# A change to a kernel

A Trainium2 kernel in Tile for eight cores. Each change is traced through the code before it is run; then its result is given, and at the end why.

## The inputs

From the reference program:

~~~python
D_MODEL = 1024
BATCH = 1
SEQ = 256
DEPTH = 2
GRID_W = 64
CTX_LEN = 256
N_MIXERS = 2
CHUNK = 128
D_FF = 2816
FFN_RES = 0.5
NORM_EPS = 1e-6
N_MOD = 9
M_HEADS = 8
M_DK = D_MODEL // 16
M_DV = D_MODEL // M_HEADS
M_QK = M_HEADS * M_DK
M_V = M_HEADS * M_DV
CONV_W = 5
M_IN = 2 * M_QK + 2 * M_V + 4 * M_HEADS
M_INIT = -1e30
R_HEADS = 4
R_DK = D_MODEL // R_HEADS
R_DV = 2 * R_DK
R_QK = R_HEADS * R_DK
R_V = R_HEADS * R_DV
R_IN = 2 * R_QK + 2 * R_V
ROPE_BASE = 10000.0
N_A = (DEPTH + 1) // 2
N_B = DEPTH // 2
kernel_name = "hybrid_mlstm_retention_macaron_dit"
F32 = jnp.float32
_drawn_inputs = setup_float32
def setup_float32(seed: int = 0) -> dict:
    key = jax.random.key(0)
    ks = jax.random.split(key, 20)
    nrm = lambda k, shape, s: jax.random.normal(k, shape, F32) * s
    x = nrm(ks[0], (BATCH, SEQ, D_MODEL), 1.0)
    c = nrm(ks[1], (BATCH, D_MODEL), 1.0)
    ctx = nrm(ks[2], (BATCH, CTX_LEN, D_MODEL), 1.0)
    c_ctx = nrm(ks[3], (D_MODEL,), 1.0)
    mod_w = nrm(ks[4], (DEPTH, D_MODEL, N_MOD * D_MODEL), 0.5 * D_MODEL ** -0.5)
    mod_b = nrm(ks[5], (DEPTH, N_MOD * D_MODEL), 0.01)
    norm_g = 1.0 + nrm(ks[6], (DEPTH, 3, D_MODEL), 0.01)
    ffn_w13 = nrm(ks[7], (DEPTH, 2, D_MODEL, 2 * D_FF), D_MODEL ** -0.5)
    ffn_w2 = nrm(ks[8], (DEPTH, 2, D_FF, D_MODEL), D_FF ** -0.5)
    m_w_in = nrm(ks[9], (N_A, D_MODEL, M_IN), D_MODEL ** -0.5)
    f_bias = jnp.linspace(3.0, 6.0, M_HEADS, dtype=F32)
    zero_h = jnp.zeros((M_HEADS,), F32)
    m_gate_b = jnp.concatenate([zero_h, f_bias, zero_h, f_bias]) + nrm(ks[10], (N_A, 4 * M_HEADS), 0.1)
    m_conv_w = nrm(ks[11], (N_A, CONV_W, 2 * M_QK), CONV_W ** -0.5)
    m_norm_g = 1.0 + nrm(ks[12], (N_A, M_V), 0.01)
    m_w_out = nrm(ks[13], (N_A, M_V, D_MODEL), M_V ** -0.5)
    r_w_in = nrm(ks[14], (N_B, D_MODEL, R_IN), D_MODEL ** -0.5)
    decay0 = jnp.log(jnp.exp2(5.0 + jnp.arange(R_HEADS, dtype=F32)) - 1.0)
    r_decay = decay0 + nrm(ks[15], (N_B, 2, R_HEADS), 0.05)
    r_norm_g = 1.0 + nrm(ks[16], (N_B, R_V), 0.01)
    r_w_out = nrm(ks[17], (N_B, R_V, D_MODEL), R_V ** -0.5)
    final_g = 1.0 + nrm(ks[18], (D_MODEL,), 0.01)
    return {"x": x, "c": c, "ctx": ctx, "c_ctx": c_ctx, "mod_w": mod_w, "mod_b": mod_b,
            "norm_g": norm_g, "ffn_w13": ffn_w13, "ffn_w2": ffn_w2, "m_w_in": m_w_in,
            "m_gate_b": m_gate_b, "m_conv_w": m_conv_w, "m_norm_g": m_norm_g, "m_w_out": m_w_out,
            "r_w_in": r_w_in, "r_decay": r_decay, "r_norm_g": r_norm_g, "r_w_out": r_w_out,
            "final_g": final_g}
def setup_float32(seed=0):
    import zlib
    import numpy as np
    out = dict(_drawn_inputs(seed))
    spreads = {}
    factors = {'mod_b': 3.616, 'norm_g': 8.0, 'm_norm_g': 8.0, 'r_norm_g': 8.0, 'final_g': 5.807}
    for name, (base, spread) in spreads.items():
        noise = np.random.default_rng([zlib.crc32(name.encode()), seed]).standard_normal(out[name].shape)
        drawn = base * np.exp(spread * noise) if base else spread * noise
        out[name] = __import__('jax').numpy.asarray(drawn.astype(out[name].dtype))
    for name, factor in factors.items():
        out[name] = (out[name] * factor).astype(out[name].dtype)
    return out
def setup_inputs():
    return {k: jnp.asarray(v).astype(jnp.bfloat16) for k, v in setup_float32(0).items()}
~~~

## The kernel

This version passes the check below. Parts that the changes do not touch are left out, as marked.

~~~python
import ml_dtypes
import numpy as np
from concourse import mybir, bass
BF = mybir.dt.bfloat16
F32 = mybir.dt.float32
I32 = mybir.dt.int32
ACT = mybir.ActivationFunctionType
ALU = mybir.AluOpType
G8 = [list(range(8))]
ALL = ("core_a", "core_b", "hbm")
EPS = 1e-6
NEG = -1e30
RK, RA, RB = 0.37552068, -3.33440307206799, 4.997372734747268
EPS_HI = float(np.float32(EPS).astype(ml_dtypes.bfloat16))
EPS_LO = EPS - EPS_HI
def input_shard_spec():
    return {
        "x": (None, ALL, None),
        "ctx": (None, ALL, None),
        "ffn_w2": (None, None, ALL, None),
        "m_norm_g": (None, ALL),
        "m_w_out": (None, ALL, None),
        "r_norm_g": (None, ALL),
        "r_w_out": (None, ALL, None),
        "r_decay": (None, None, ("core_a", "core_b")),
    }
def _tables():
    inv = 10000.0 ** (-np.arange(64, dtype=np.float64) / 64)
    t = np.arange(256)
    ang = np.concatenate([inv[:, None] * (t // 64)[None, :], inv[:, None] * (t % 64)[None, :]], axis=0)
    rope = np.stack([np.cos(ang), np.sin(ang)], axis=1).astype(np.float32)
    s = np.arange(128)
    fw = s[:, None] <= s[None, :]
    bw = s[:, None] >= s[None, :]
    eye = np.eye(128)
    con = np.stack([eye, fw, bw], axis=1)
    return rope, con.astype(ml_dtypes.bfloat16)
def kernel(tc, ins, outs):
# ... lines 39 to 51 left out
    ]
    from contextlib import ExitStack
    with ExitStack() as st:
        cp, wp, ap, tp, pp = [st.enter_context(p) for p in pools]
        dma = nc.sync.dma_start
        tset = [None]
        def table(i):
            if tset[0] == i:
                return
            tset[0] = i
            nc.scalar.add_instruction(mybir.InstLoadActFuncSet(
                name=nc.get_next_instruction_name(), engine=mybir.EngineType.Activation, act_func_set_id=i))
        def bank(name, n=512, dt=F32, tag="mm", bufs=None):
            if bufs is None:
                return pp.tile([128, n], dt, name=name, tag=tag, bufs=2)
            return pp.tile([128, n], dt, name=name, tag=tag, bufs=bufs)
        sc_raw = cp.tile([128, 2, 8], BF, name="sc_raw")
        nc.scalar.dma_start(out=sc_raw[:, 0, :], in_=ins["c"][0, :].rearrange("(p k) -> p k", k=8))
        nc.scalar.dma_start(out=sc_raw[:, 1, :], in_=ins["c_ctx"][:].rearrange("(p k) -> p k", k=8))
        con = cp.tile([128, 3, 128], BF, name="con")
        dec = cp.tile([128, 2], BF, name="dec")
        tok = cp.tile([64, 1024], BF, name="tok")
        mb6 = cp.tile([6, 384], BF, name="mb6")
        fg8 = cp.tile([8, 128], BF, name="fg8")
        vecs = cp.tile([128, 128], BF, name="vecs")
        nc.scalar.dma_start(out=con[:], in_=con_d[:, :].rearrange("p (a b) -> p a b", a=3))
        nc.scalar.dma_start(out=tok[0:32, :], in_=ins["x"][0, :, :])
        nc.scalar.dma_start(out=tok[32:64, :], in_=ins["ctx"][0, :, :])
        modw = {}
        def load_mod(l, j, gate):
            w = wp.tile([128, 8, 384], BF, name=f"modw{l}{j}", tag="modw", bufs=3)
            modw[l, j] = w
            gate(w[0:1, 0, 0:1])
            dma(out=w[:], in_=ins["mod_w"][l, :, :].rearrange("(p k) n -> p k n", k=8)[:, :, bass.ds(pid * 384 + 3072 * j, 384)])
        w13, w2 = {}, {}
        def load_w13(l, i, a, gate):
            if a == 0:
                w13[l, i] = wp.tile([128, 8, 2, 352], BF, name=f"w13_{l}{i}", tag="w13", bufs=2)
            w = w13[l, i]
            gate(w[0:1, 0, a, 0:1])
            dma(out=w[:, :, a, :], in_=ins["ffn_w13"][l, i, :, :].rearrange("(k p) (a c) -> p k a c", p=128, a=2)[:, :, a, bass.ds(pid * 352, 352)])
        def load_w2(l, i, gate):
            v = wp.tile([128, 3, 1024], BF, name=f"w2_{l}{i}", tag="w2", bufs=3)
            w2[l, i] = v
            gate(v[0:1, 0, 0:1])
            dma(out=v[:, 0:2, :], in_=ins["ffn_w2"][l, i, 0:256, :].rearrange("(m p) n -> p m n", p=128))
            dma(out=v[0:96, 2, :], in_=ins["ffn_w2"][l, i, 256:352, :])
        wi = ins["m_w_in"][0, :, :].rearrange("(k p) n -> p k n", p=128)
        wqk = wp.tile([128, 8, 128], BF, name="wqk")
        wvog = wp.tile([128, 8, 256], BF, name="wvog")
        wg = wp.tile([128, 8, 32], BF, name="wg")
        gb = cp.tile([128, 4], BF, name="gb")
        cw = cp.tile([128, 5], BF, name="cw")
        mng = cp.tile([128, 1], BF, name="mng")
        wmo = wp.tile([128, 1024], BF, name="wmo")
        def load_qk(gate):
            gate(wqk[0:1, 0, 0:1])
            dma(out=wqk[:, :, 0:64], in_=wi[:, :, bass.ds(pid * 64, 64)])
            dma(out=wqk[:, :, 64:128], in_=wi[:, :, bass.ds(pid * 64 + 512, 64)])
            csrc = ins["m_conv_w"][0, :, :].rearrange("j n -> n j")
            dma(out=cw[0:64, :], in_=csrc[bass.ds(pid * 64, 64), :])
            dma(out=cw[64:128, :], in_=csrc[bass.ds(pid * 64 + 512, 64), :])
        def load_vog(gate):
            gate(wvog[0:1, 0, 0:1])
            dma(out=wvog[:, :, 0:128], in_=wi[:, :, bass.ds(pid * 128 + 1024, 128)])
            dma(out=wvog[:, :, 128:256], in_=wi[:, :, bass.ds(pid * 128 + 2048, 128)])
            dma(out=wg[:], in_=wi[:, :, 3072:3104])
            dma(out=gb[:], in_=ins["m_gate_b"][0, :].rearrange("(g h) -> g h", h=8)[:, bass.ds(pid, 1)].rearrange("g h -> (g h)").partition_broadcast(128))
            dma(out=mng[:], in_=ins["m_norm_g"][0, :].rearrange("(p o) -> p o", o=1))
            done.add("vog")
        rope = cp.tile([128, 2, 256], F32, name="rope")
        rng = cp.tile([128, 2], BF, name="rng")
        def load_mo(gate):
            gate(wmo[0:1, 0:1])
            dma(out=wmo[:], in_=ins["m_w_out"][0, :, :])
            dma(out=fg8[:], in_=ins["final_g"][:].rearrange("(c f) -> c f", f=128))
            dma(out=rng[:], in_=ins["r_norm_g"][0, :].rearrange("(e p) -> p e", p=128))
            dma(out=rope[:], in_=rope_d[:, :].rearrange("p (a b) -> p a b", a=2))
        ri = ins["r_w_in"][0, :, :].rearrange("(k p) n -> p k n", p=128)
        head, half = pid // 2, pid % 2
        wrqk = wp.tile([128, 8, 2, 256], BF, name="wrqk")
        wrv = wp.tile([128, 8, 768], BF, name="wrv")
        wro = wp.tile([128, 2, 1024], BF, name="wro")
        def load_rqk(i, gate):
            gate(wrqk[0:1, 0, i, 0:1])
            dma(out=wrqk[:, :, i, :], in_=ri[:, :, bass.ds(head * 256 + 1024 * i, 256)])
        def load_rv(i, gate):
            gate(wrv[0:1, 0, i * 256:i * 256 + 1])
            o = (pid * 256 + 2048, pid * 256 + 2304 - half * 512, pid * 256 + 4096)[i]
            dma(out=wrv[:, :, i * 256:i * 256 + 256], in_=ri[:, :, bass.ds(o, 256)])
        def load_ro(gate):
            gate(wro[0:1, 0, 0:1])
            dma(out=wro[:], in_=ins["r_w_out"][0, :, :].rearrange("(e p) n -> p e n", p=128))
        from functools import partial
        pieces = [
            partial(load_w13, 0, 0, 1), partial(load_w2, 0, 0), partial(load_mod, 0, 1), partial(load_mod, 0, 2), load_qk,
            load_vog, load_mo,
            partial(load_w13, 0, 1, 0), partial(load_w13, 0, 1, 1), partial(load_w2, 0, 1),
            partial(load_mod, 1, 0), partial(load_mod, 1, 1), partial(load_mod, 1, 2),
            partial(load_w13, 1, 0, 0), partial(load_w13, 1, 0, 1), partial(load_w2, 1, 0),
            partial(load_rqk, 1), partial(load_rv, 0), partial(load_rv, 1), partial(load_rqk, 0), partial(load_rv, 2),
            load_ro, partial(load_w13, 1, 1, 0), partial(load_w13, 1, 1, 1), partial(load_w2, 1, 1),
        ]
        loaded = set()
        def hook(n):
            for _ in range(min(n, len(pieces))):
                p = pieces.pop(0)
                p(lambda ap: nc.vector.memset(ap, 0.0))
                loaded.add((p.func.__name__,) + p.args if hasattr(p, "func") else (p.__name__,))
        def need(*key):
            while key not in loaded:
                hook(1)
        free = lambda ap: None
        load_mod(0, 0, free)
        dma(out=mb6[:], in_=ins["mod_b"][:, :].rearrange("l (j n) -> (l j) n", j=3)[:, bass.ds(pid * 384, 384)])
        dma(out=vecs[0:48, :], in_=ins["norm_g"][:, :, :].rearrange("l j (c f) -> (l j c) f", f=128))
        dma(out=dec[:], in_=ins["r_decay"][0, :, 0].partition_broadcast(128))
        load_w13(0, 0, 0, free)
        ident = con[:, 0, :]
        conf = cp.tile([128, 3, 128], F32, name="conf")
        mask = cp.tile([128, 2, 128], F32, name="mask")
        ones_t = cp.tile([128, 128], F32, name="ones_t")
# ... lines 174 to 178 left out
        neg = cp.tile([128, 3, 128], BF, name="neg")
        nc.gpsimd.tensor_scalar(neg[:, 0:2, :], conf[:, 1:3, :], -1.0, None, ALU.mult)
        nc.gpsimd.memset(neg[:, 2, :], -1.0)
        ones_b = cp.tile([128, 128], BF, name="ones_b")
        nc.gpsimd.memset(ones_b[:], 1.0)
        epsm = cp.tile([128, 128], BF, name="epsm")
        nc.gpsimd.memset(epsm[0:64, :], EPS_HI / 64)
        nc.gpsimd.memset(epsm[64:128, :], EPS_LO / 64)
        onesm = cp.tile([128, 128], BF, name="onesm")
        nc.vector.memset(onesm[:], 1.0 / 1024)
        vt = cp.tile([128, 74], F32, name="vt")
        ng = lambda l, j: vt[:, (l * 3 + j) * 8:(l * 3 + j) * 8 + 8]
        modb = vt[:, 56:74]
        sc = cp.tile([128, 2, 8], BF, name="sc")
        def sigmoid(o, e, i):
            nc.scalar.activation(e, i, ACT.Exp, scale=-1.0)
            nc.vector.tensor_scalar(e, e, 1e38, 1.0, ALU.min, ALU.add)
            nc.vector.reciprocal(o, e)
        xT = {}
        def start():
            table(6)
            scf = cp.tile([128, 2, 8], F32, name="scf")
            sigmoid(scf[:], scf[:], sc_raw[:])
            nc.vector.tensor_tensor(sc[:], scf[:], sc_raw[:], ALU.mult)
            tp_ps = bank("tp_ps", 512, BF)
            for ch in range(8):
                nc.tensor.transpose(tp_ps[:, ch * 64:(ch + 1) * 64], tok[:, ch * 128:(ch + 1) * 128], ident[0:64, 0:64])
            tpv = tp_ps[:].rearrange("p (c t) -> p c t", c=8)
            vt_ps = bank("vt_ps", 128, BF, tag="misc")
            g = modulation(0, [0])
            for s, o in (("c", 32), ("x", 0)):
                t = ap.tile([128, 8, 32], F32, name=f"res_{s}", tag=f"res_{s}")
                nc.vector.tensor_copy(t[:], tpv[:, :, o:o + 32])
                xT[s] = t
                sqs[s] = square(t, s, "in" + s)
            for m in range(3):
                nc.tensor.transpose(vt_ps[:, m * 6:m * 6 + 6], mb6[:, m * 128:(m + 1) * 128], ident[0:6, 0:6])
            nc.vector.tensor_copy(vt[:, 56:74].rearrange("p (a m) -> p m a", m=3), vt_ps[:, 0:18].rearrange("p (m a) -> p m a", m=3))
            next(g)
            nc.tensor.transpose(vt_ps[:, 32:80], vecs[0:48, :], ident[0:48, 0:48])
            nc.vector.tensor_copy(vt[:, 0:48], vt_ps[:, 32:80])
            rr["c"] = rms(sqs["c"], "c", "inc")
            decay()
            for _ in g:
                pass
        def start2():
            rr["x"] = rms(sqs["x"], "x", "inx")
            warm(20)
        def allgather(dst, src, stream):
            with tc.collective(replica_groups=G8, shared_outs=[dst[:]], sems=1, stream=stream) as cc:
                (sem,) = cc.sems
                inc = cc.remote_dma_broadcast_einops(dst[:], src[:], remote_sem=sem, repeat="R p f -> S p R f")
                cc.wait_inc(sem, inc, acquire=[dst[:]])
        def alltoall(dst, src, stream):
            with tc.collective(replica_groups=G8, shared_outs=[dst[:]], sems=1, stream=stream) as cc:
                (sem,) = cc.sems
                inc = cc.remote_dma_broadcast_einops(dst[:], src[:], remote_sem=sem, rearrange="R p S f -> S p R f")
                cc.wait_inc(sem, inc, acquire=[dst[:]])
        mods = {}
        def modulation(l, js):
            n = len(js)
            ps = bank(f"mod_ps{l}{js[0]}", 18, tag="misc")
            for a, j in enumerate(js):
                for m in range(3):
                    o = (a * 3 + m) * 2
                    for k in range(8):
                        nc.tensor.matmul(ps[:, o:o + 2], lhsT=modw[l, j][:, k, m * 128:(m + 1) * 128], rhs=sc[:, :, k], start=(k == 0), stop=(k == 7))
            mine = ap.tile([128, n * 6], F32, name=f"mod_mine{l}{js[0]}", tag="modmine")
            b = modb[:, l * 9 + 3 * js[0]:l * 9 + 3 * js[0] + 3 * n]
            nc.vector.tensor_tensor(
                mine[:].rearrange("p (m s) -> p m s", s=2), ps[:, 0:6 * n].rearrange("p (m s) -> p m s", s=2),
                b.unsqueeze(2).to_broadcast([128, 3 * n, 2]), ALU.add)
            full = cp.tile([128, 8, n * 6], F32, name=f"mod{l}{js[0]}")
            allgather(full, mine, "m")
            if l == 0 and js[0] == 0:
                hook(1)
            if l:
                warm(14)
            yield 0.65 * n, 3.0, 0, "mod2" if l else None
            for a, j in enumerate(js):
                if n > 1:
                    fl = cp.tile([128, 24, 2], F32, name=f"modc{l}{j}")
                    nc.vector.tensor_copy(fl[:].rearrange("p (r m) s -> p r (m s)", m=3), full[:, :, a * 6:a * 6 + 6])
                    fv = fl[:]
                else:
                    fv = full[:].rearrange("p r (m s) -> p (r m) s", s=2)
                for si, s in ((1, "c"), (0, "x")):
                    if l == 1 and j == 2 and s == "c":
                        continue
                    v = lambda m: fv[:, m * 8:(m + 1) * 8, si]
                    gs = cp.tile([128, 8], F32, name=f"gs{l}{j}{s}")
                    nc.vector.scalar_tensor_tensor(gs[:], v(1), 1.0, ng(l, j), ALU.add, ALU.mult)
                    gt = cp.tile([128, 8], F32, name=f"gt{l}{j}{s}")
                    nc.gpsimd.tensor_scalar(gt[:], v(2), 1.0 if j == 1 else 0.5, None, ALU.mult)
                    mods[l, j, s] = (gs, v(0), gt)
        bc = lambda v: v.unsqueeze(2).to_broadcast([128, 8, 32])
        def rsqrt(o, i, n, nm, between=()):
            t = tp.tile([128, 32], F32, name=f"rt_{nm}", tag="rsq_t")[:, 0:n]
            q = tp.tile([128, 32], F32, name=f"rq_{nm}", tag="rsq_q")[:, 0:n]
            nc.vector.tensor_scalar(q.bitcast(I32), i.bitcast(I32), -0.5, float(0x5F3759DF), ALU.mult, ALU.add)
            for f in between:
                f()
            nc.vector.tensor_tensor(t, q, i, ALU.mult)
            nc.vector.tensor_tensor(t, t, q, ALU.mult)
            nc.vector.scalar_tensor_tensor(t, t, RA, t, ALU.add, ALU.mult)
            nc.vector.scalar_tensor_tensor(o, t, RB, q, ALU.add, ALU.mult)
        def square(x, s, nm):
            sq = tp.tile([128, 8, 32], BF, name=f"sq_{nm}", tag=f"sq_{s}")
            nc.scalar.activation(sq[:], x[:], ACT.Square)
            return sq
        def rms(sq, s, nm, tail=False):
            ps = bank(f"ss_{nm}", 32, tag="misc")
            nc.tensor.matmul(ps[:, :], lhsT=epsm[:], rhs=ones_b[:, 0:32], start=True, stop=False)
            for ch in range(8):
                nc.tensor.matmul(ps[:, :], lhsT=onesm[:], rhs=sq[:, ch, :], start=False, stop=(ch == 7))
            r = tp.tile([128, 32], F32, name=f"r_{nm}", tag=f"r_{s}")
            if tail:
                nc.scalar.activation(r[:], ps[:, :], ACT.Ln)
                nc.scalar.activation(r[:], r[:], ACT.Exp, scale=-0.5)
            else:
                rsqrt(r[:], ps[:, :], 32, nm)
            return r
        sqs, rr = {}, {}
        xgs = {}
        def scaled(l, j, s):
            xg = tp.tile([128, 8, 32], F32, name=f"xg_n{l}{j}{s}", tag=f"xg_{s}")
            nc.vector.tensor_tensor(xg[:], xT[s][:], bc(mods[l, j, s][0][:]), ALU.mult)
            return xg
        after = {"f00": (0, 1), "m": (0, 2), "f01": (1, 0), "f10": (1, 1), "r": (1, 2)}
        def norm_gather(l, j, s, name=None):
            nm = f"n{l}{j}{s}"
            while (l, j, s) not in mods:
                yield 0, 0.5, 1
            gs, sh, _ = mods[l, j, s]
            x = xT[s]
            xg = xgs.pop(s, None) or scaled(l, j, s)
            tail = s == "x" and l == 1 and j > 0
            r = rr.pop(s, None) or rms(sqs[s], s, nm, tail)
            nc.vector.scalar_tensor_tensor(xg[:], xg[:], 1.0 if tail else RK, r[:].unsqueeze(1).to_broadcast([128, 8, 32]), ALU.mult, ALU.mult)
            h = ap.tile([128, 256], BF, name=f"h_{nm}", tag=f"h_{s}")
            nc.vector.tensor_tensor(h[:].rearrange("p (t c) -> p c t", c=8), xg[:], bc(sh), ALU.add)
            hT = ap.tile([128, 8, 256], BF, name=f"hT_{nm}", tag=f"hT_{s}", bufs=1)
            allgather(hT, h, s)
            if nm == "n12x":
                warm(30)
            if nm == "n00x":
                hook(5)
            if nm in ("n01x", "n02x"):
                hook(2)
            yield 0.25, 6.0, 0, name
            return hT
        def warm(n, tag="mm"):
            ps = bank(f"warm{nc.get_next_instruction_name()}", tag=tag)
            for _ in range(n):
                nc.tensor.matmul(ps[:, 0:256], lhsT=ident, rhs=con[:, 0:2, :], start=True, stop=True)
        def feat(hT, k):
            return hT[:].rearrange("p r (t c) -> p (r t) c", c=8)[:, :, k]
        def project_out(nm, s, gate, ktiles, lhs, rhs):
            src = ap.tile([128, 8, 256], BF, name=f"src_{nm}", tag=f"src_{s}", bufs=1)
            last = len(ktiles) - 1
            dn = [bank(f"dn_{nm}_{c2}", tag="dn" if c2 % 2 == 0 else "mm") for c2 in range(3 if last else 1)]
            def down(c2, a, k):
                ch, kp = c2 * 2 + a, ktiles[k]
                nc.tensor.matmul(dn[c2][:, a * 256:(a + 1) * 256], lhsT=lhs(k, kp, ch), rhs=rhs(k, kp), start=(k == 0), stop=(k == last))
            if last:
                for c2 in range(3):
                    for k in range(last):
                        down(c2, 0, k)
            for c2 in range(4):
                if c2 >= len(dn):
                    dn.append(bank(f"dn_{nm}_{c2}", tag="dn" if c2 % 2 == 0 else "mm"))
                ps = dn[c2]
                for a in range(2):
                    for k in range(last + 1):
                        if not (last and a == 0 and c2 < 3 and k < last):
                            down(c2, a, k)
                o = src[:, :, c2 * 64:(c2 + 1) * 64].rearrange("p s (a t) -> p a s t", a=2)
                i = ps[:].rearrange("p (a s t) -> p a s t", a=2, s=8)
                if c2 % 2 == 0:
                    for a in range(2):
                        nc.scalar.activation(o[:, a], i[:, a], ACT.Copy, scale=gate[:, c2 * 2 + a:c2 * 2 + a + 1])
                else:
                    g = gate[:, c2 * 2:c2 * 2 + 2].unsqueeze(2).unsqueeze(3).to_broadcast([128, 2, 8, 32])
                    nc.vector.tensor_tensor(o, i, g, ALU.mult)
                if c2 < 3 and nm not in ("mc", "mx"):
                    yield 0.27 * len(ktiles), 0, 0
            rec = ap.tile([128, 8, 256], BF, name=f"rec_{nm}", tag=f"hT_{s}", bufs=1)
            alltoall(rec, src, s)
            tail = nm in ("f10x", "rx", "f11x")
            if tail:
                table(6)
            if nm == "mx":
                hook(2)
            if nm in ("mx", "f01x", "f10x"):
                warm(20 if nm == "mx" else 8, "misc")
            yield 0.27 * len(ktiles), 3.7, 1, nm + "sum"
            if nm in ("rx", "f11x"):
                warm(24)
            ps = bank(f"sum_{nm}", 256, tag="misc")
            for r in range(8):
                nc.tensor.matmul(ps[:, :], lhsT=ident, rhs=rec[:, r, :], start=(r == 0), stop=(r == 7))
            t = ap.tile([128, 8, 32], F32, name=f"res_{nm}", tag=f"res_{s}")
            nc.vector.tensor_tensor(t[:], xT[s][:], ps[:, :].rearrange("p (c t) -> p c t", c=8), ALU.add)
            if nm in ("f00c", "f00x"):
                hook(1)
            xT[s] = t
            sqs[s] = square(t, s, nm)
            nxt = (*after.get(nm[:-1], (9, 9)), s)
            if nxt in mods:
                xgs[s] = scaled(*nxt)
            if nm in ("rx", "f11x"):
                warm(8)
            yield 1.05, 1.0, 1, nm + "ng"
        MT = (128, 128, 96)
        def ffn(l, j, i, s):
            nm = f"f{l}{i}{s}"
            hT = yield from norm_gather(l, j, s, f"F{l}{i}{s}")
            need("load_w2", l, i)
            w, v = w13[l, i], w2[l, i]
            table(18)
            hid = ap.tile([128, 3, 256], BF, name=f"hid_{nm}", tag=f"hid_{s}")
            for mt, mp in enumerate(MT):
# ... lines 401 to 409 left out
                sl = tp.tile([128, 256], F32, name=f"sl_{nm}_{mt}", tag="sl")
                nc.scalar.activation(sl[0:mp, :], ps[0:mp, 0:256], ACT.Silu)
                nc.vector.tensor_tensor(hid[0:mp, mt, :], sl[0:mp, :], ps[0:mp, 256:512], ALU.mult)
                if (l, i) == (0, 0):
                    if mt == 1 and s == "x":
                        hook(1)
                elif mt == 0 and nm not in ("f01c", "f11x"):
                    hook(2)
                yield 1.05, 0, 0
            yield from project_out(nm, s, mods[l, j, s][2], MT,
                        lambda k, kp, ch: v[0:kp, k, ch * 128:(ch + 1) * 128], lambda k, kp: hid[0:kp, k, :])
        cwf = cp.tile([128, 5], F32, name="cwf")
        dg = cp.tile([128, 5, 128], BF, name="dg")
        mngf = cp.tile([128, 1], F32, name="mngf")
        def mlstm_consts():
            nc.vector.tensor_copy(cwf[:], cw[:])
            for j in range(5):
                nc.vector.tensor_scalar(dg[:, j, :], ident, cwf[:, j:j + 1], None, ALU.mult)
            nc.vector.tensor_scalar(mngf[:], mng[:], 0.5, None, ALU.mult)
        vaug = cp.tile([128, 4, 130], BF, name="vaug")
        nc.gpsimd.memset(vaug[:], 1.0)
        negr = cp.tile([128, 256], F32, name="negr")
        nc.gpsimd.memset(negr[:], NEG)
        qk = {s: cp.tile([64, 2, 256], BF, name=f"qk_{s}") for s in "cx"}
        raw = {s: cp.tile([128, 260], BF, name=f"raw_{s}") for s in "cx"}
        for s in "cx":
            nc.gpsimd.memset(raw[s][:], 0.0)
        ucol = {s: cp.tile([128, 2, 2], F32, name=f"ucol_{s}") for s in "cx"}
        uctx = cp.tile([128, 2, 2], F32, name="uctx")
        minit = cp.tile([128, 2], F32, name="minit")
        done = set()
        def mlstm(s):
            si = 0 if s == "c" else 1
            nm = f"m{s}"
            if s == "c":
                while "vog" not in done:
                    yield 0, 0.5, 0
                mlstm_consts()
            hT = yield from norm_gather(0, 1, s, s + "G1")
            table(6)
            gps = bank(f"g_{nm}", 64, tag="misc")
            for b in range(2):
                for k in range(8):
                    nc.tensor.matmul(gps[:, b * 32:(b + 1) * 32], lhsT=feat(hT, k)[:, b * 128:(b + 1) * 128], rhs=wg[:, k, :], start=(k == 0), stop=(k == 7))
            gt = ap.tile([128, 2, 4], F32, name=f"gt_{nm}", tag="gt")
            gsel = gps[:].rearrange("p (b g h) -> p b g h", b=2, h=8)[:, :, :, bass.ds(pidv, 1)].rearrange("p b g o -> p b (g o)")
            nc.vector.tensor_tensor(gt[:], gsel, gb[:].unsqueeze(1).to_broadcast([128, 2, 4]), ALU.add)
            hook(1)
            fg = gt[:, :, 1::2]
            ig = gt[:, :, 0::2].rearrange("p b d -> p d b")
            e = tp.tile([128, 2, 2], F32, name=f"e_{nm}", tag="e")
            nc.scalar.activation(e[:], fg, ACT.Abs)
            nc.scalar.activation(e[:], e[:], ACT.Exp, scale=-1.0)
            nc.scalar.activation(e[:], e[:], ACT.Ln, bias=1.0)
            table(0)
            yield 0.9, 0, 0, s + "G2"
            nc.vector.scalar_tensor_tensor(fg, fg, 0.0, e[:], ALU.min, ALU.subtract)
            hi = ap.tile([128, 2, 4], BF, name=f"hi_{nm}", tag="hi")
            lo = ap.tile([128, 2, 4], BF, name=f"lo_{nm}", tag="lo")
            nc.vector.tensor_copy(hi[:], gt[:])
            nc.vector.tensor_tensor(lo[:], gt[:], hi[:], ALU.subtract)
            yield 0, 0, 0, s + "Q"
            ps = bank(f"qk_{nm}")
            for k in range(8):
                nc.tensor.matmul(ps[:, 0:256], lhsT=wqk[:, k, :], rhs=feat(hT, k), start=(k == 0), stop=(k == 7))
            nc.scalar.activation(raw[s][:, 2:258], ps[:, 0:256], ACT.Copy)
            yield 1.05, 0, 0, s + "V0"
            vps = pp.tile([128, 2, 512], F32, name=f"vog_{nm}", tag="big", bufs=1)
            def vo(b):
                for k in range(8):
                    nc.tensor.matmul(vps[:, b, 0:256], lhsT=feat(hT, k)[:, b * 128:(b + 1) * 128], rhs=wvog[:, k, :], start=(k == 0), stop=(k == 7))
            vo(0)
            yield 1.05, 0, 0, s + "U"
            ups = bank(f"u_{nm}")
            for d in range(2):
                for b in range(2):
                    o = ups[:, d * 256 + b * 128:d * 256 + (b + 1) * 128]
                    terms = [(b, 2 * d, ident), (b, 2 * d + 1, neg[:, d, :])]
                    if b == 1 - d:
                        terms.append((1 - b, 2 * d + 1, neg[:, 2, :]))
                    terms = [(v[:, tb, g:g + 1], m) for tb, g, m in terms for v in (hi, lo)]
                    for n, (col, m) in enumerate(terms):
                        nc.tensor.matmul(o, lhsT=col.to_broadcast([128, 128]), rhs=m, start=(n == 0), stop=(n == len(terms) - 1))
            M = ap.tile([128, 2, 256], F32, name=f"M_{nm}", tag="M")
            nc.vector.tensor_tensor_scan(M[:, 0, :], ups[:, 0:256], negr[:], NEG if si == 0 else minit[:, 0:1], ALU.max, ALU.max)
            nc.vector.tensor_tensor_scan(M[:, 1, :][:, ::-1], ups[:, 256:512][:, ::-1], negr[:], NEG if si == 0 else minit[:, 1:2], ALU.max, ALU.max)
            bps = bank(f"b_{nm}", 8, tag="misc")
            for d in range(2):
                for b in range(2):
                    terms = [(tri[d], b)] + ([(ones_b[:], 1 - b)] if b == 1 - d else [])
                    terms = [(m, v[:, tb, 2 * d + 1:2 * d + 2]) for m, tb in terms for v in (hi, lo)]
                    for n, (m, col) in enumerate(terms):
                        nc.tensor.matmul(bps[:, d * 2 + b:d * 2 + b + 1], lhsT=m, rhs=col, start=(n == 0), stop=(n == len(terms) - 1))
            if si == 0:
                terms = [v[:, b, 1::2] for b in range(2) for v in (hi, lo)]
                for n, col in enumerate(terms):
                    nc.tensor.matmul(bps[:, 4:6], lhsT=ones_b[:], rhs=col, start=(n == 0), stop=(n == 3))
            bcol = tp.tile([128, 6], F32, name=f"bcol_{nm}", tag="bcol")
            nc.vector.tensor_copy(bcol[:, 0:6 if si == 0 else 4], bps[:, 0:6 if si == 0 else 4])
            bc4 = bcol[:, 0:4].rearrange("p (d b) -> p d b", d=2)
            nc.vector.tensor_tensor(ucol[s][:], ig, bc4, ALU.subtract)
            if si == 0:
                nc.vector.tensor_tensor(minit[:, 0:1], M[:, 0, 255:256], bcol[:, 4:5], ALU.add)
                nc.vector.tensor_tensor(minit[:, 1:2], M[:, 1, 0:1], bcol[:, 5:6], ALU.add)
                nc.vector.tensor_tensor(uctx[:], ucol[s][:], bcol[:, 4:6].unsqueeze(2).to_broadcast([128, 2, 2]), ALU.add)
            P, W = {}, {}
            keys = [("c", 0), ("c", 1)] + ([("x", 0), ("x", 1)] if si else [])
            for ks, kk in keys:
                W[ks, kk] = tp.tile([128, 2, 256], F32, name=f"W_{nm}_{ks}{kk}", tag=f"W{ks}{kk}", bufs=2 if ks == "c" else 1)
            if si:
                yield 1.6, 0, 0, s + "WC"
                for kk in range(2):
                    for d in range(2):
                        nc.scalar.activation(W["c", kk][:, d, :], M[:, d, :], ACT.Exp, bias=uctx[:, d, kk:kk + 1], scale=-1.0)
                yield 0, 0, 0, s + "MD"
            else:
                yield 1.6, 0, 0, s + "MD"
            md = tp.tile([128, 2, 2, 128], F32, name=f"md_{nm}", tag="md")
            nc.vector.tensor_tensor(md[:], M[:].rearrange("p d (b t) -> p d b t", b=2), mask[:].unsqueeze(2).to_broadcast([128, 2, 2, 128]), ALU.add)
            so = ap.tile([128, 2, 128], F32, name=f"so_{nm}", tag="so")
            def seg_v1():
                vo(1)
                nc.scalar.activation(vaug[:, 2 * si:2 * si + 2, 0:128], vps[:, :, 0:128], ACT.Copy)
                nc.scalar.activation(so[:], vps[:, :, 128:256], ACT.Tanh, scale=0.5)
            def seg_cv():
                cps = bank(f"cv_{nm}")
                for a in range(2):
                    for j in range(5):
                        nc.tensor.matmul(cps[0:64, a * 256:(a + 1) * 256], lhsT=dg[:, j, a * 64:(a + 1) * 64], rhs=raw[s][:, j:j + 256], start=(j == 0), stop=(j == 4))
                sg = tp.tile([64, 512], F32, name=f"sgm_{nm}", tag="sgm", bufs=1)
                nc.scalar.activation(sg[:], cps[0:64, :], ACT.Tanh, scale=0.5)
                nc.vector.scalar_tensor_tensor(qk[s][:].rearrange("p a t -> p (a t)"), sg[:], 1.0, cps[0:64, :], ALU.add, ALU.mult)
            for f in (seg_cv, seg_v1) if si else (seg_v1, seg_cv):
                yield 0 if f is (seg_cv if si else seg_v1) else 1.2, 0, 0, s + ("V1" if f is seg_v1 else "CV")
                f()
            yield 1.3, 0, 0, s + "W"
# ... lines 546 to 560 left out
            cl = tp.tile([128, 2, 2], F32, name=f"cl_{nm}", tag="cl")
            nc.vector.tensor_tensor(cl[:], mcp[:, :].rearrange("p (d b) -> p d b", d=2), bc4, ALU.add)
            nc.scalar.activation(cl[:], cl[:], ACT.Exp, scale=-1.0)
            table(18 if si else 6)
            warm(4, "dn")
            yield 1.0, 0, 0, s + "S"
            for ks, kk in keys:
# ... lines 568 to 570 left out
                Pt = ap.tile([128, 2, 256], BF, name=f"P_{nm}_{ks}{kk}", tag=f"P{ks}{kk}", bufs=2 if ks == "c" else 1)
# ... lines 572 to 577 left out
                P[ks, kk] = Pt
            if si == 0:
                warm(5, "dn")
            yield 0.6, 0, 0, s + "N"
            nps = pp.tile([128, 2, 512], F32, name=f"num_{nm}", tag="big", bufs=1)
            for b in range(2):
                for d in range(2):
                    ks = [q for q in keys if q[0] != s or (q[1] <= b if d == 0 else q[1] >= b)]
                    for n, q in enumerate(ks):
                        nc.tensor.matmul(nps[:, b, d * 256:d * 256 + 129], lhsT=P[q][:, d, b * 128:(b + 1) * 128], rhs=vaug[:, 2 * "cx".index(q[0]) + q[1], 0:129], start=(n == 0), stop=(n == len(ks) - 1))
            if si:
                done.add("num")
            yield 0.8, 0, 0, s + "H1"
            nv = nps[:].rearrange("p b (d e) -> p b d e", d=2)
            clv = cl[:].rearrange("p d b -> p b d")
            rd = tp.tile([128, 2, 2], F32, name=f"rd_{nm}", tag="rd")
# ... lines 594 to 597 left out
            hs = [tp.tile([128, 128], F32, name=f"hs_{nm}{b}", tag=f"hs{b}") for b in range(2)]
            st6 = tp.tile([128, 2, 6], F32, name=f"st_{nm}", tag="st6")
            mvr = tp.tile([128, 2, 2], F32, name=f"mv_{nm}", tag="mvr")
            rs = tp.tile([128, 2], F32, name=f"rs_{nm}", tag="rs")
            y = tp.tile([128, 2, 128], BF, name=f"y_{nm}", tag="ym")
# ... lines 603 to 612 left out
            yield 0, 0, 0, s + "H3"
            rsqrt(rs[:], rs[:], 2, nm, [partial(nc.vector.scalar_tensor_tensor, hs[b][:], hs[b][:], mvr[:, b, 0:1], so[:, b, :], ALU.subtract, ALU.mult) for b in range(2)])
            for b in range(2):
                nc.vector.tensor_scalar(y[:, b, :], hs[b][:], rs[:, b:b + 1], RK, ALU.mult, ALU.mult)
            yield 0, 0, 0, s + "T"
            yT = ap.tile([128, 256], BF, name=f"yT_{nm}", tag="yT")
# ... lines 619 to 621 left out
            nc.vector.tensor_scalar(yT[:], tps[:, :], mngf[:, 0:1], None, ALU.mult)
            if si:
                warm(8, "dn")
            yield 0.25, 0.3, 1, s + "D"
            yield from project_out(nm, s, mods[0, 1, s][2], (128,),
                        lambda k, kp, ch: wmo[:, ch * 128:(ch + 1) * 128], lambda k, kp: yT[:, :])
        rngf = cp.tile([128, 2], F32, name="rngf")
        vr = cp.tile([128, 4, 512], BF, name="vr")
        krT = cp.tile([128, 2, 512], BF, name="krT")
        D = cp.tile([128, 4, 256], F32, name="D")
        lg = cp.tile([128, 2], F32, name="lg")
        lnk = cp.tile([128, 1], F32, name="lnk")
        nc.gpsimd.memset(lnk[:], float(np.log(0.0625)))
        Db = ap.tile([128, 4, 256], F32, name="E", tag="src_x", bufs=1)
        def decay_tables():
            kw = dict(allow_small_or_imprecise_dtypes=True)
            for kb in range(4):
                for n, t in enumerate((D, Db)):
                    base = (256 - 128 * kb) if n == 0 else (256 + 128 * kb if kb < 2 else 128 * (kb - 2))
                    sg = 1 if n == 0 else -1
                    nc.gpsimd.iota(t[:, kb, :], pattern=[[sg, 256]], base=base, channel_multiplier=-sg, **kw)
                    if kb >= 2:
                        nc.gpsimd.affine_select(t[:, kb, :], t[:, kb, :], pattern=[[sg, 256]], base=base, channel_multiplier=-sg,
                                                compare_op=ALU.is_ge, fill=1e30)
        def decay():
            nc.scalar.activation(lg[:], dec[:], ACT.Abs)
            nc.scalar.activation(lg[:], lg[:], ACT.Exp, scale=-1.0)
            nc.scalar.activation(lg[:], lg[:], ACT.Ln, bias=1.0)
            nc.vector.scalar_tensor_tensor(lg[:], dec[:], 0.0, lg[:], ALU.min, ALU.subtract)
            nc.vector.tensor_scalar(lg[:], lg[:], -1e-20, None, ALU.min)
            for n, t in enumerate((D, Db)):
                nc.scalar.activation(t[:], t[:], ACT.Exp, scale=lg[:, n:n + 1], bias=lnk[:, 0:1])
            table(18)
        def rqk(hT, i, nm):
            ps = bank(nm)
            for a in range(2):
                if a:
                    yield 1.05, 0, 0
                for k in range(8):
                    nc.tensor.matmul(ps[:, a * 256:(a + 1) * 256], lhsT=wrqk[:, k, i, a::2], rhs=feat(hT, k), start=(k == 0), stop=(k == 7))
            return ps
        def rope_to(dst_e, dst_o, ps, nm):
            pv = ps[:].rearrange("p (a t) -> p a t", a=2)
            mc = tp.tile([128, 2, 256], BF, name=f"mc_{nm}", tag="mc")
            ms = tp.tile([128, 2, 256], BF, name=f"ms_{nm}", tag="ms")
            nc.vector.tensor_tensor(mc[:], pv, rope[:, 0:1, :].to_broadcast([128, 2, 256]), ALU.mult)
            nc.vector.tensor_tensor(ms[:], pv, rope[:, 1:2, :].to_broadcast([128, 2, 256]), ALU.mult)
            nc.vector.tensor_tensor(dst_e, mc[:, 0, :], ms[:, 1, :], ALU.subtract)
            nc.vector.tensor_tensor(dst_o, ms[:, 0, :], mc[:, 1, :], ALU.add)
        def rv(hT, si):
            for b in range(2):
                ps = bank(f"rv{si}{b}")
                for k in range(8):
                    if k == 4:
                        yield 1.05, 0, 0
                    nc.tensor.matmul(ps[:, :], lhsT=feat(hT, k)[:, b * 128:(b + 1) * 128], rhs=wrv[:, k, 0:512], start=(k == 0), stop=(k == 7))
                nc.scalar.activation(vr[:, 2 * si + b, :], ps[:, :], ACT.Copy)
                yield 1.05, 0, 0
        def retention_ctx():
            hT = yield from norm_gather(1, 1, "c")
            need("load_rv", 1)
            ps = yield from rqk(hT, 1, "rk_c")
            nc.scalar.activation(krT[:, :, 0:256], ps[:].rearrange("p (a t) -> p a t", a=2), ACT.Copy)
            yield 1.05, 0, 0
            yield from rv(hT, 0)
            done.add("rc")
        def retention_x():
            nc.vector.tensor_scalar(rngf[:], rng[:], 0.5, None, ALU.mult)
            hT = yield from norm_gather(1, 1, "x")
            need("load_ro")
            table(0)
            hook(3)
            qrT = ap.tile([128, 2, 256], BF, name="qrT", bufs=1)
            psq = yield from rqk(hT, 0, "rq_x")
            rope_to(qrT[:, 0, :], qrT[:, 1, :], psq, "q")
            yield 1.05, 0, 0
            psk = yield from rqk(hT, 1, "rk_x")
            rope_to(krT[:, 0, 256:512], krT[:, 1, 256:512], psk, "k")
            yield 1.05, 0, 0
            yield from rv(hT, 1)
            sg = ap.tile([128, 2, 256], F32, name="sg", bufs=1)
            while "rc" not in done:
                yield 0, 0.5, 0
            Pt = ap.tile([128, 4, 256], BF, name="Pr", bufs=1)
# ... lines 706 to 711 left out
            yT = ap.tile([128, 2, 256], BF, name="ryT", bufs=1)
            st6 = tp.tile([128, 2, 6], F32, name="st_r", tag="st6")
            mvr = tp.tile([128, 2, 2], F32, name="mv_r", tag="mvr")
            rs = tp.tile([128, 2], F32, name="rs_r", tag="rs")
            yn = tp.tile([128, 2, 256], F32, name="yn_r", tag="md")
            y = tp.tile([128, 2, 256], BF, name="y_r", tag="y")
            def rg(b):
                ps = bank(f"rg{b}", tag="dn")
                for k in range(8):
                    nc.tensor.matmul(ps[:, 0:256], lhsT=feat(hT, k)[:, b * 128:(b + 1) * 128], rhs=wrv[:, k, 512:768], start=(k == 0), stop=(k == 7))
                nc.scalar.activation(sg[:, b, :], ps[:, 0:256], ACT.Tanh, scale=0.5)
                return partial(nc.vector.scalar_tensor_tensor, sg[:, b, :], sg[:, b, :], 1.0, ps[:, 0:256], ALU.add, ALU.mult)
            fin = [rg(0)]
            ops = [bank("ro0", tag="mm"), bank("ro1", tag="mm")]
# ... lines 726 to 734 left out
            nc.vector.tensor_scalar(rs[:], mvr[:, :, 1], EPS, None, ALU.add)
            yn_op = [partial(nc.vector.scalar_tensor_tensor, yn[:, b, :], ops[b][:, 0:256], mvr[:, b, 0:1], sg[:, b, :], ALU.subtract, ALU.mult) for b in range(2)]
            rsqrt(rs[:], rs[:], 2, "r", [yn_op[0]])
            tps = [bank(f"ryt{b}", 256, BF, tag="misc") for b in range(2)]
            for b in range(2):
# ... lines 740 to 749 left out
                        nc.vector.tensor_scalar(yT[:, e, b * 128:(b + 1) * 128], tps[b][:, e * 128:(e + 1) * 128], rngf[:, e:e + 1], None, ALU.mult)
                if b == 0:
                    warm(6, "dn")
            yield from project_out("rx", "x", mods[1, 1, "x"][2], (128, 128),
                        lambda k, kp, ch: wro[:, k, ch * 128:(ch + 1) * 128], lambda k, kp: yT[:, k, :])
        decay_tables()
        def stream_c():
            yield from ffn(0, 0, 0, "c")
            yield from mlstm("c")
            yield from ffn(0, 2, 1, "c")
            yield from ffn(1, 0, 0, "c")
            yield from retention_ctx()
        def stream_x():
            yield 0, 0.2, 0
            start2()
            yield from ffn(0, 0, 0, "x")
            yield from mlstm("x")
            yield from ffn(0, 2, 1, "x")
            yield from ffn(1, 0, 0, "x")
            yield from retention_x()
            yield from ffn(1, 2, 1, "x")
        def stream_m():
            yield 0, 0.8, 0
            nc.vector.tensor_tensor(D[:], D[:], Db[:], ALU.add)
            while not modw.get((0, 2)):
                yield 0, 1.0, 0
            yield 0, 5.5, 0
            yield from modulation(0, [1, 2])
            while not modw.get((1, 2)) or "num" not in done:
                yield 0, 0.3, 1
            yield 0, 0, 0, "mod1"
            yield from modulation(1, [0, 1, 2])
        def mark(k):
            done.add(k)
        def run(streams):
            now, last = 0.0, None
            script = ("cG1 cG2 cQ cV0 cU f00xsum cMD cV1 f00xng cCV cW cME cS cN cH1 xG1 cH2 xG2 xQ cH3 xV0 cT xU "
                      "xWC xMD xCV xV1 xW xME xS cD xN xH1 xH2 mod1 xH3 mcsum xT mcng xD mod2 F01c mxsum").split()
            name = {g: None for g in streams}
            ready = {g: (0.1 * n, 0) for n, g in enumerate(streams)}
            start()
            for _ in range(100000):
                if not ready:
                    break
                free_ = [g for g in ready if name[g] not in script[1:]]
                able = [g for g in free_ if ready[g][0] <= now]
                if able:
                    g = min(able, key=lambda q: (not (script and name[q] == script[0]), -ready[q][1], q is not last, ready[q][0]))
                else:
                    g = min(free_, key=lambda q: ready[q][0])
                now = max(now, ready[g][0])
                try:
                    if script and name[g] == script[0]:
                        script.pop(0)
                    cost, lat, urgent, *nxt = next(g)
                    name[g] = nxt[0] if nxt else None
                except StopIteration:
                    del ready[g]
                    continue
                now += cost
                ready[g] = (now + lat, urgent)
                if cost > 0.5:
                    last = g
            assert not ready, (script, name)
        E = mybir.EngineType
        with tc.manual_schedule(engines={E.PE, E.Activation, E.DVE, E.SP}):
            run([stream_c(), stream_x(), stream_m()])
        x = xT["x"]
        r = rms(sqs["x"], "x", "fin", True)
        xg = tp.tile([128, 8, 32], F32, name="xg_fin", tag="xg_x")
        fps8 = bank("fps8", 128, BF, tag="misc")
        nc.tensor.transpose(fps8[:, 0:8], fg8[:], ident[0:8, 0:8])
        fing = cp.tile([128, 8], F32, name="fing")
        nc.vector.tensor_copy(fing[:], fps8[:, 0:8])
        nc.vector.tensor_tensor(xg[:], x[:], bc(fing[:]), ALU.mult)
        hf = ap.tile([128, 8, 32], BF, name="hf")
# ... lines 826 to 830 left out
        om = ap.tile([128, 256], BF, name="om", tag="h_x")
        nc.vector.tensor_copy(om[:], fps[:, :])
        every = ap.tile([128, 8, 256], BF, name="every", tag="hT_x", bufs=1)
# ... lines 834 to 837 left out
~~~

## The check

Each version is built for the chip and then run in the instruction-level simulator with its race detector on. The run must end, and the outputs must be finite and agree with the reference within bounds. A version can fail by a data race, a semaphore race, a deadlock, NaN or inf, wrong values, a read of memory that it has not written, or a refusal by the build. The simulator fills memory that was never written with NaN and refuses most reads of bytes that still belong to an earlier tile. Tile gives a tile its slot at its first write; tiles of one tag take their slots in the order in which the code first writes them, while other ready work may be reordered; a deadlock over slots is found when the kernel is built.

## Change 1, to the kernel above

~~~diff
--- before.py
+++ after.py
@@ -144,8 +144,8 @@
             dma(out=wro[:], in_=ins["r_w_out"][0, :, :].rearrange("(e p) n -> p e n", p=128))
         from functools import partial
         pieces = [
-            partial(load_w13, 0, 0, 1), partial(load_w2, 0, 0), partial(load_mod, 0, 1), partial(load_mod, 0, 2), load_qk,
-            load_vog, load_mo,
+            partial(load_w13, 0, 0, 1), partial(load_w2, 0, 0), partial(load_mod, 0, 1), load_qk,
+            load_vog, load_mo, partial(load_mod, 0, 2),
             partial(load_w13, 0, 1, 0), partial(load_w13, 0, 1, 1), partial(load_w2, 0, 1),
             partial(load_mod, 1, 0), partial(load_mod, 1, 1), partial(load_mod, 1, 2),
             partial(load_w13, 1, 0, 0), partial(load_w13, 1, 0, 1), partial(load_w2, 1, 0),
@@ -235,7 +235,7 @@
                 inc = cc.remote_dma_broadcast_einops(dst[:], src[:], remote_sem=sem, rearrange="R p S f -> S p R f")
                 cc.wait_inc(sem, inc, acquire=[dst[:]])
         mods = {}
-        def modulation(l, js):
+        def modulation(l, js, name=None):
             n = len(js)
             ps = bank(f"mod_ps{l}{js[0]}", 18, tag="misc")
             for a, j in enumerate(js):
@@ -254,7 +254,7 @@
                 hook(1)
             if l:
                 warm(14)
-            yield 0.65 * n, 3.0, 0, "mod2" if l else None
+            yield 0.65 * n, 3.0, 0, "mod2" if l else name
             for a, j in enumerate(js):
                 if n > 1:
                     fl = cp.tile([128, 24, 2], F32, name=f"modc{l}{j}")
@@ -322,7 +322,7 @@
             if nm == "n12x":
                 warm(30)
             if nm == "n00x":
-                hook(5)
+                hook(3)
             if nm in ("n01x", "n02x"):
                 hook(2)
             yield 0.25, 6.0, 0, name
@@ -367,8 +367,8 @@
             tail = nm in ("f10x", "rx", "f11x")
             if tail:
                 table(6)
-            if nm == "mx":
-                hook(2)
+            if nm in ("mx", "f00c"):
+                hook(2 if nm == "mx" else 1)
             if nm in ("mx", "f01x", "f10x"):
                 warm(20 if nm == "mx" else 8, "misc")
             yield 0.27 * len(ktiles), 3.7, 1, nm + "sum"
@@ -444,7 +444,6 @@
             if s == "c":
                 while "vog" not in done:
                     yield 0, 0.5, 0
-                mlstm_consts()
             hT = yield from norm_gather(0, 1, s, s + "G1")
             table(6)
             gps = bank(f"g_{nm}", 64, tag="misc")
@@ -469,6 +468,8 @@
             nc.vector.tensor_copy(hi[:], gt[:])
             nc.vector.tensor_tensor(lo[:], gt[:], hi[:], ALU.subtract)
             yield 0, 0, 0, s + "Q"
+            if s == "c":
+                mlstm_consts()
             ps = bank(f"qk_{nm}")
             for k in range(8):
                 nc.tensor.matmul(ps[:, 0:256], lhsT=wqk[:, k, :], rhs=feat(hT, k), start=(k == 0), stop=(k == 7))
@@ -504,6 +505,8 @@
                 terms = [v[:, b, 1::2] for b in range(2) for v in (hi, lo)]
                 for n, col in enumerate(terms):
                     nc.tensor.matmul(bps[:, 4:6], lhsT=ones_b[:], rhs=col, start=(n == 0), stop=(n == 3))
+            if si:
+                hook(1)
             bcol = tp.tile([128, 6], F32, name=f"bcol_{nm}", tag="bcol")
             nc.vector.tensor_copy(bcol[:, 0:6 if si == 0 else 4], bps[:, 0:6 if si == 0 else 4])
             bc4 = bcol[:, 0:4].rearrange("p (d b) -> p d b", d=2)
@@ -771,10 +774,12 @@
         def stream_m():
             yield 0, 0.8, 0
             nc.vector.tensor_tensor(D[:], D[:], Db[:], ALU.add)
-            while not modw.get((0, 2)):
+            while not modw.get((0, 1)):
                 yield 0, 1.0, 0
             yield 0, 5.5, 0
-            yield from modulation(0, [1, 2])
+            yield from modulation(0, [1])
+            yield 0, 0, 0, "modA"
+            yield from modulation(0, [2], "modB")
             while not modw.get((1, 2)) or "num" not in done:
                 yield 0, 0.3, 1
             yield 0, 0, 0, "mod1"
@@ -783,8 +788,8 @@
             done.add(k)
         def run(streams):
             now, last = 0.0, None
-            script = ("cG1 cG2 cQ cV0 cU f00xsum cMD cV1 f00xng cCV cW cME cS cN cH1 xG1 cH2 xG2 xQ cH3 xV0 cT xU "
-                      "xWC xMD xCV xV1 xW xME xS cD xN xH1 xH2 mod1 xH3 mcsum xT mcng xD mod2 F01c mxsum").split()
+            script = ("cG1 cG2 cQ cV0 cU f00xsum cMD cV1 f00xng cCV cW cME cS cN cH1 xG1 cH2 xG2 xQ cH3 xV0 modA cT xU "
+                      "xWC xMD xCV xV1 xW xME xS cD modB xN xH1 xH2 mod1 xH3 mcsum xT mcng xD mod2 F01c mxsum").split()
             name = {g: None for g in streams}
             ready = {g: (0.1 * n, 0) for n, g in enumerate(streams)}
             start()
~~~

### Trace

1. Hunks, in diff order.
 - `pieces`: `partial(load_mod, 0, 2)` moves from 4th place to 7th, behind `load_qk`, `load_vog`, `load_mo` (tag `modw`, 3 slots).
 - `modulation` takes `name`, which becomes the label of its yield when `l` is 0.
 - `n00x` pops 3 pieces instead of 5.
 - `project_out` pops 1 at `f00c`; `mx` stays at 2.
 - `mlstm_consts()` moves from before `norm_gather` to the start of segment cQ (`cwf`, `dg`, `mngf`).
 - A `hook(1)` is added in segment xU, between the `bps` matmuls and the `bcol` copy.
 - `stream_m` splits `modulation(0, [1, 2])` into `[1]` and `[2]`, adding one collective on stream "m" and one `misc` bank.
 - `script` gains modA after xV0 and modB after cD.

2. Numbering of the new list: 1 w13_00 half 1, 2 w2_00, 3 mod01, 4 qk, 5 vog, 6 mo, 7 mod02, 8 and 9 w13_01, 10 w2_01, 11 mod10, 12 mod11, 13 mod12, 14 w13_10 half 0. Pops: `modulation(0,[0])` gives 1. `n00x` then gives 4 (w2_00, mod01, qk). `f00x` at mt 1, the `f00c` exchange and the `f00c` sum, in whichever order the timing gives, reach 7. The `mlstm("c")` hook in cG1 gives 8, `f00xsum` 9, `n01x` 11, the `mlstm("x")` hook in xG1 12, the new xU hook 13, `mx` 15. The old counts were 13 after xG1 and 15 after `mx`, so everything from w13_10 onward keeps its place.

3. Does `need("load_w2", 0, 0)` in ffn still hold? Piece 2 is popped in `n00x`, issued during the 6.0 latency of `n00c`. If it were not, `need` would pop it. Keys are unchanged by reordering.

4. Can `mlstm("c")` stall at `while "vog" not in done`? Stream c itself ran the `f00c` exchange hook, at a count of 4 or more, so at least piece 5 is out by then. `load_vog` runs `done.add("vog")`, and `wg` and `gb` are written before cG1 reads them.

5. Moved constants: `mlstm_consts` reads `cw` (piece 4) and `mng` (piece 5). Both DMAs are issued before cQ. `dg` is first read in `seg_cv` at cCV, and `mngf` at cT, both after cQ in the script. The x pass reads the same tiles later. Nothing reads them between the old place and the new one.

6. Is `wmo` (piece 6) in place? Its first reader is `project_out("mc")` in segment cD. Piece 6 is out by the end of the `f00c` sum, long before cD.

7. Slots of `modw`: mod00, mod01 and mod02 take the three, and mod10, mod11, mod12 reuse them in that order. The gate is a DVE memset, and DVE and PE run in the written order, so a memset traced before the last reader of its slot would block DVE.
 - mod10 is popped in `n01x`; the mod00 matmuls ran in `start()`.
 - mod11 is popped in xG1; the mod01 matmuls precede cG1, because `norm_gather(0,1,"c")` spins until `(0,1,"c")` is in `mods`.
 - mod12 needs the matmuls of `modulation(0,[2])`.

8. Suspicion: are those last matmuls in segment modB, which follows xU? A label names the segment that starts when it is selected. `yield 0, 0, 0, "modA"` precedes the `modulation(0, [2], "modB")` call, so modA holds the 24 matmuls, the `mine` add and the allgather; modB holds only the reading of `full`. The script puts modA before cT and xU, so the mod12 memset waits on PE work already ahead of it. Without the deferred hook, mod12 would have been popped at xG1, before modA; the lower count of 12 there is what avoids this.

9. Is `modw[0, 2]` defined at modA? Piece 7 is popped by the end of the `f00c` sum. Its DMA waits for its own memset in a slot never used, so PE waits for a finite transfer.

10. Can the scheduler in `run` starve? `free_` drops streams whose label is in `script[1:]`. At script[0] = modA, c is at cT and x at xU; m must be at modA. Before `mods` is filled for j = 1 m had no held label, since `modulation(0,[1])` yields None; the `next` that fills `mods` for j = 1 runs straight on to the modA yield. At script[0] = modB, c is held at mcsum (no inner yields for `mc`), x at xN, and m is labelled modB, so `free_` is [m] and `now` advances. After modB m polls unlabelled until "num" is added in xN, then shows mod1, held until its turn. No stream set is empty.

11. Values of the split. With n = 1, `fv` is `full` viewed as 24 by 2, the path j = 0 already takes; column `m*2+s` of rank r lands at index `3r+m`. The bias slice is `modb[:, 3:6]` for j = 1 and `modb[:, 6:9]` for j = 2. The gate factor depends on j only. `v(0)` is now a view of `full`, a `cp` tile named by `js[0]`: mod01 and mod02 are distinct names. `cp` shrinks: 384 bytes plus two times 192 become two times 192.

12. Is `mods[0,2,*]` late for anyone? `project_out("mc")` consults `(0,2,"c")` at mcsum, after modB, and `norm_gather(0,2,s)` spins otherwise. `mods[0,1,s][2]` in `project_out` comes from the earlier call.

13. PSUM: `mod_ps02` uses `misc`, two slots. The printed neighbours `g_mx` and `b_mx` are written and read in one segment each, and `mod_ps02` is drained by `mine` in modA. The Trainium skill's PSUM page says the first matmul of a group clears bits over the whole bank; the groups here are serial by `o`, each finished before the next starts, so a cleared bit harms no open sum. The two tiles hold different banks. The cT transposes (lines 619 to 621) are left out, but lie wholly in a later segment.

14. The added collective sits at the same script place on every core. DVE first waits on its result at modB; its send depends on `mine` in modA, ahead of all that. `mine` reuses tag `modmine`, whose previous holder's gather was consumed before cG1. Engine legality: `gt` on GpSimd reads `full` in SBUF. The added xU hook is a DVE memset on SBUF and an SP DMA; neither touches `bps`.

15. Weighing: no fault follows from the printed lines. The riskiest new access is the mod12 gate memset in xU into the slot of mod02; it is closed by the script order "xV0 modA cT xU", with the last mod02 matmuls in modA. Some doubt remains for the left-out lines. The forecast is that the version passes.

Verdict before the run: it passes the check (chance of passing: 90 in 100).

### Result

The version passed the check.

## Why change 1 passed

A near version deadlocked:

~~~text
concourse.bass_interp.DeadlockException: Deadlock detected!
Tile rec_mx_1395 (needed by I-1396, InstRemoteDMABroadcastHostgenTriggerAnt from kernel.py::233) is waiting for a slot of tag 'hT_x' of pool 'act' (bufs=1); all of that tag's slots are held by hT_n01x_839.
Tile modw12_945 (needed by I-946, InstMemset from kernel.py::159) is waiting for a slot of tag 'modw' of pool 'wts' (bufs=3); all of that tag's slots are held by modw02_589, modw10_848, modw11_942.
Tile vog_mx_986 (needed by I-987, InstMatmult from kernel.py::481) is waiting for a slot of tag 'big' of pool 'ps' (bufs=1); all of that tag's slots are held by num_mc_903.
[cut]
~~~

From that version to this one:

~~~diff
--- before.py
+++ after.py
@@ -454,5 +454,5 @@
             gsel = gps[:].rearrange("p (b g h) -> p b g h", b=2, h=8)[:, :, :, bass.ds(pidv, 1)].rearrange("p b g o -> p b (g o)")
             nc.vector.tensor_tensor(gt[:], gsel, gb[:].unsqueeze(1).to_broadcast([128, 2, 4]), ALU.add)
-            hook(1 if s == "c" else 2)
+            hook(1)
             fg = gt[:, :, 1::2]
             ig = gt[:, :, 0::2].rearrange("p b d -> p d b")
@@ -506,4 +506,6 @@
                 for n, col in enumerate(terms):
                     nc.tensor.matmul(bps[:, 4:6], lhsT=ones_b[:], rhs=col, start=(n == 0), stop=(n == 3))
+            if si:
+                hook(1)
             bcol = tp.tile([128, 6], F32, name=f"bcol_{nm}", tag="bcol")
             nc.vector.tensor_copy(bcol[:, 0:6 if si == 0 else 4], bps[:, 0:6 if si == 0 else 4])
~~~

The place closest to breaking is the gate memset of `load_mod(1, 2)`, which takes the `modw` slot (three buffers) of `modw[0, 2]`. That slot is free only after the 24 matmuls of `modulation(0, [2])`, which run in segment modA. The script puts modA after xV0 and before xU. The new lines `if si:` / `hook(1)` sit in xU, and `hook(1)` in xG1 stops at piece 12, mod11. The memset is therefore behind modA's matmuls in the written order that PE and DVE keep.

The near version had `hook(1 if s == "c" else 2)`, so xG1 popped mod11 and mod12 together. Its message shows `modw12_945`, needed by memset I-946, waiting on `modw02_589`, `modw10_848` and `modw11_942`. DVE stops there. PE stops before modA, at I-987 of xV0, because `vog_mx_986` waits for `num_mc_903`. The remaining readers of `num_mc` are likely in cH2, partly left out, behind the memset on DVE. That closes the cycle. `rec_mx_1395` waiting on `hT_n01x_839` is a consequence.

The deciding rule comes from the code and the message: a slot's next first write must not precede, on an in-order engine, work that the release of that slot depends on. Settled by the build: the near version gave no program. A run on a chip: not run.

The trace in hindsight. The forecast was right. Steps 7 and 8 decided it: the mod12 memset needs modA's matmuls first, and "the lower count of 12 there is what avoids this" is exactly what the near version shows. The counts recompute: 1, 4, 7, 8, 9, 11, 12, 13, 15; the old ones 13 after xG1 and 15 after `mx`. Step 8's 24 matmuls and step 11's bytes also hold. Step 9's "by the end of the f00c sum" rests on `f00x` mt 1 coming earlier, a matter of timing; the cG1 hook brings the count to 7 in any case. Steps 13 and 14 lean on left-out lines for cT and the pools; the pass settles these for the build and the simulator only.

To carry over. When a prefetch pop moves in a kernel with a written engine order, count which piece each hook pops, and check that the last readers of the slot it reuses, and what those readers wait for, are not behind its gate memset.
